# A change to a kernel

A Trainium2 kernel in Tile. Each change is traced through the code before it is run; then its result is given, and at the end why.

## The inputs

From the reference program:

~~~python
D_MODEL = 1024
BATCH = 1
SEQ = 256
DEPTH = 2
N_GROUPS = 4
GROUP = D_MODEL // N_GROUPS
CHUNK = 64
HGRN_HEADS = 4
GLA_HEADS = 4
GLA_KEY = GROUP // (2 * GLA_HEADS)
GLA_GATE_RANK = 16
GLA_GATE_NORM = 16.0
RWKV_HEADS = 4
RWKV_HEAD = GROUP // RWKV_HEADS
RWKV_DECAY_RANK = 64
RWKV_A_RANK = 64
RWKV_V_RANK = 32
RWKV_GATE_RANK = 160
RWKV_LNX_EPS = 64e-5
RET_HEADS = 4
RET_KEY = GROUP // RET_HEADS
ROPE_BASE = 10000.0
HGRN_COLS = (GROUP, GROUP, GROUP, GROUP)
GLA_COLS = (GLA_HEADS * GLA_KEY, GLA_HEADS * GLA_KEY, GROUP, GLA_GATE_RANK, GROUP)
RWKV_COLS = (GROUP, GROUP, GROUP, RWKV_DECAY_RANK, RWKV_A_RANK, RWKV_GATE_RANK)
RET_COLS = (GROUP, GROUP, GROUP, GROUP)
MIXER_COLS = (sum(HGRN_COLS), sum(GLA_COLS), sum(RWKV_COLS), sum(RET_COLS))
IN_COLS = sum(MIXER_COLS)
FFN_DENSE = 2816
N_EXPERTS = 8
TOP_K = 2
FFN_EXPERT = 1408
N_DENSE = (DEPTH + 1) // 2
N_MOE = DEPTH // 2
DN_ALPHA = (2.0 * DEPTH) ** 0.25
DN_BETA = (8.0 * DEPTH) ** -0.25
~~~

The reference program's inputs, by name, type and shape:

~~~text
x: float32 [1, 256, 1024]
positions: int32 [1, 256]
w_in: float32 [2, 1024, 3888]
w_out: float32 [2, 1024, 1024]
ln1_g: float32 [2, 1024]
ln1_b: float32 [2, 1024]
ln2_g: float32 [2, 1024]
ln2_b: float32 [2, 1024]
hgrn_lb_logits: float32 [2, 256]
hgrn_norm_g: float32 [2, 64]
gla_gate_w2: float32 [2, 16, 128]
gla_gate_b: float32 [2, 128]
gla_norm_g: float32 [2, 64]
rwkv_mu: float32 [2, 1056]
rwkv_w0: float32 [2, 256]
rwkv_w2: float32 [2, 64, 256]
rwkv_a0: float32 [2, 256]
rwkv_a2: float32 [2, 64, 256]
rwkv_g2: float32 [2, 160, 256]
rwkv_k_k: float32 [2, 256]
rwkv_k_a: float32 [2, 256]
rwkv_r_k: float32 [2, 4, 64]
rwkv_lnx_g: float32 [2, 256]
rwkv_lnx_b: float32 [2, 256]
rwkv_v0: float32 [1, 256]
rwkv_v1: float32 [1, 256, 32]
rwkv_v2: float32 [1, 32, 256]
ffn_w_gate: float32 [1, 1024, 2816]
ffn_w_up: float32 [1, 1024, 2816]
ffn_w_down: float32 [1, 2816, 1024]
moe_router: float32 [1, 1024, 8]
moe_w_gate: float32 [1, 8, 1024, 1408]
moe_w_up: float32 [1, 8, 1024, 1408]
moe_w_down: float32 [1, 8, 1408, 1024]
~~~

## The kernel

This version passes the check below. Parts that the changes do not touch are left out, as marked.

~~~python
import math
from contextlib import ExitStack, contextmanager
import numpy as np
import concourse.bass as bass
import concourse.tile as tile
from concourse import mybir
F32 = mybir.dt.float32
F32R = mybir.dt.float32r
U8 = mybir.dt.uint8
I32 = mybir.dt.int32
AF = mybir.ActivationFunctionType
OP = mybir.AluOpType
AX = mybir.AxisListType
PSUM = bass.MemoryType.PSUM
D = 1024
T = 256
KT = 8
HID = 2816
FE = 1408
NE = 8
ALPHA = 4.0 ** 0.25
LN_EPS = 1e-5
O_HGRN, O_GLA, O_RWKV, O_RET = 0, 1024, 1808, 2864
LEVELS = (1, 2, 4, 8, 16, 32, 64)
# ... lines 25 to 31 stand in the diff
HP, OUTK = 60, (6, 4, 0, 2)
TAIL, DT = 4, 4
WARM_NORM, WARM_LAST, WARM_ROUTE = 12, 24, 12
LATE = (0, 2)
FR, FI, FC, FH, FG = 2, 0, 2, 6, 1
def shape_constants():
# ... lines 38 to 57 left out
    same = (a // 64 == b // 64)
    blocks["cum"] = np.concatenate([(same & (a < b)), (same & (a <= b))], 1).astype(np.float32)
    blocks["ident"] = np.eye(128, dtype=np.float32)
    blocks["id64"] = np.concatenate([np.eye(64, dtype=np.float32)] * 2, 0)
    blocks["ones2"] = same.astype(np.float32)
# ... lines 63 to 66 left out
    blocks["rmask"] = np.concatenate([np.concatenate([even, even], 0), np.concatenate([odd, odd], 0)], 1)
    off = []
    for m in (16, 32):
        off.append(((j // (2 * m) == i // (2 * m)) & (j % (2 * m) < m) & (i % (2 * m) >= m)))
    off = np.concatenate(off, 1).astype(np.float32)
    blocks["off"] = np.concatenate([off, off], 0)
    swap = np.zeros((128, 128), np.float32)
    swap[t ^ 32, t] = 1.0
    blocks["swap"] = swap
    half = 32
    invf = (np.float32(10000.0) ** (-np.arange(half, dtype=np.float32) / np.float32(half))).astype(np.float32)
    col = np.zeros((128, 4), np.float32)
    col[:, 0] = invf[t % 32]
    col[:, 1] = np.where(t % 64 < 32, -1.0, 1.0)
    blocks["col"] = col
    lg = np.log(np.float32(1.0) - np.float32(2.0) ** (np.float32(-5.0) - np.arange(4, dtype=np.float32))).astype(np.float32)
# ... lines 83 to 85 left out
    blocks["ret"] = np.concatenate(dec, 1).astype(np.float32)
    blocks["before"] = (a < b).astype(np.float32) - 1024.0 * (a == b)
    e16 = np.eye(16, dtype=np.float32).reshape(1, 256)
    blocks["e16"] = np.broadcast_to(e16, (128, 256)).copy()
# ... lines 90 to 92 left out
    blocks["msk"] = np.concatenate([masks[m] for m in LEVELS], 1).astype(np.float32)
    off, cat, n = {}, [], 0
    for k, v in blocks.items():
        off[k] = (n, v.shape[1])
        n += v.shape[1]
        cat.append(v)
    return np.concatenate(cat, 1).astype(np.float32), off
CST, COFF = shape_constants()
class Build:
    def __init__(self, tc, I, out, ctx, dbg=None, stop=None, general=False):
        self.tc, self.nc, self.I, self.out, self.ctx = tc, tc.nc, I, out, ctx
        self.dbg, self.stop, self.general = dbg or {}, stop, general
        self.pool = lambda name, bufs=1, **k: ctx.enter_context(tc.tile_pool(name=name, bufs=bufs, **k))
    def act(self, out, in_, func=AF.Copy, **k):
        self.nc.scalar.activation(out=out, in_=in_, func=func, **k)
    def tt(self, out, a, b, op, eng=None):
        return (eng or self.nc.vector).tensor_tensor(out=out, in0=a, in1=b, op=op)
    def ts(self, out, a, s1, s2, op0, op1=None, eng=None):
        k = {"op1": op1} if op1 is not None else {}
        self.last_ts = (eng or self.nc.vector).tensor_scalar(out=out, in0=a, scalar1=s1, scalar2=s2, op0=op0, **k)
    def stt(self, out, a, s, b, op0, op1):
        self.nc.vector.scalar_tensor_tensor(out=out, in0=a, scalar=s, in1=b, op0=op0, op1=op1)
    def mm(self, out, lhsT, rhs, start, stop):
        return self.nc.tensor.matmul(out=out, lhsT=lhsT, rhs=rhs, start=start, stop=stop)
    def tr(self, out, in_, ident):
        self.nc.tensor.transpose(out, in_, ident)
# ... lines 119 to 122 left out
    def split(self, H, L, src, eng=None):
        self.act(H, src)
        self.tt(L, src, H.bitcast(F32), OP.subtract, eng)
# ... lines 126 to 128 left out
    def setup(self):
# ... lines 130 to 135 left out
        self.ident = self.main.tile([128, 128], F32, name="ident")
# ... lines 137 to 155 left out
        self.ps = {k: ctx.enter_context(self.tc.tile_pool(name="ps_" + k, bufs=b, space=PSUM, reuse_waits="tile")) for k, b in n.items()}
    def bank(self, k, n=None):
        return self.ps[k].tile([128, 512], F32, name=n or "bank_" + k, tag="bank_" + k)
    def acc(self, n=None):
        return self.bank("acc", n)
    def mx(self, n=None):
        return self.bank(self.side, n)
    def tmp(self, kb, shape, dt=F32, n=None):
        b = {"r": {2: T2R, 4: T4R, 8: 1}, "o": {2: T2O, 8: 2}}[self.side][kb]
        return self.mp.tile(shape, dt, name=n or f"t{kb}", tag=f"t{kb}", bufs=b)
    def t2(self, shape, dt=F32, n=None):
        return self.tmp(2, shape, dt, n)
    def keep_warm(self, n):
        b = self.acc()
        for _ in range(n):
# ... lines 171 to 182 left out
    def pieces(self, raw, n, pool=None, eng=None):
        nk, W = raw.shape[1], raw.shape[2]
        for k0 in range(0, nk, n):
            m = min(n, nk - k0)
            H, L = ((pool or self.hlp).tile([128, m, W], F32R, name=x, **({"bufs": DHL} if pool else {})) for x in ("wH", "wL"))
# ... lines 188 to 198 left out
        ps = [self.acc("Pws_ps1") for _ in ms]
# ... lines 200 to 209 left out
        ps = [self.acc("Pas_ps1") for _ in range(2)]
# ... lines 211 to 243 left out
    def between(self, n):
        if sum([self.step() for _ in range(n)]):
# ... lines 246 to 249 left out
    def down(self, w, nk, aH, aL, ps, done, order=None, pool=None):
# ... lines 251 to 253 left out
        for tt in range(2):
# ... lines 255 to 282 left out
    def to_xt(self, z, tt, scale=None, bias=None, bank="acc"):
        if tt == 0:
            self.XT = self.xtp.tile([128, KT, 2, T], F32R, name="XT")
        for k0 in (0, 4):
            p = self.bank(bank)
            if scale is not None:
                with self.tc.issue_after(self.last):
                    self.mm(p, bias, self.eye40[:, k0:k0 + 4, None].to_broadcast([40, 4, 128]), True, False)
            for k in range(4):
                c = slice((k0 + k) * 128, (k0 + k + 1) * 128)
                o = p[:, k * 128:(k + 1) * 128]
                if scale is None:
                    self.tr(o, z[:, tt, c], self.ident)
                else:
                    self.xt_last = self.mm(o, z[:, tt, c], scale, False, k == 3).ins
            src = p.rearrange("p (k t) -> p k t", k=4)
            H, L = (self.XT[:, k0:k0 + 4, x, tt * 128:(tt + 1) * 128] for x in range(2))
            self.act(H, src)
            self.tt(L, src, H.bitcast(F32), OP.subtract)
    def rstd(self, out, var, eps, pool):
        n = list(var.shape[1:])
        ve = pool.tile([128] + n, F32, name="rs_ve", bufs=2)
        self.ts(ve, var, float(eps), None, OP.add)
        self.last_ve = self.last_ts.ins
        self.last_pow = self.tt(out, ve, self.mhalf[:, 0:1].to_broadcast([128] + n), OP.pow, self.nc.gpsimd).ins
    def bcast(self, t, row):
        self.nc.scalar.dma_start(t, row.rearrange("(a n) -> a n", a=1).to_broadcast(list(t.shape)))
        return t
    def run(self):
        nc, tc, I = self.nc, self.tc, self.I
# ... lines 313 to 317 left out
        with tc.tile_pool(name="xt", bufs=1) as self.xtp:
            with tc.tile_pool(name="mc", bufs=1) as self.mcp, tc.tile_pool(name="raw", bufs=2 if self.general else RAWB) as self.rawp, \
# ... lines 320 to 325 left out
    def layer(self, l, res):
        nc, tc = self.nc, self.tc
        tile_pool = lambda c, name, **k: c.enter_context(tc.tile_pool(name=name, bufs=1, reuse_waits="tile", **k))
        with tc.tile_pool(name=f"lay{l}", bufs=1) as self.lp, ExitStack() as ctx:
            with ExitStack() as c2:
# ... lines 331 to 336 stand in the diff
                            self.to_xt(x0, tt)
                self.YT = self.lp.tile([128, KT, 2, T], F32R, name="YT")
                with tc.tile_pool(name=f"rw{l}", bufs=1, side=("left", "right")[l]) as self.rp, \
                        tc.tile_pool(name=f"ot{l}", bufs=1, side=("right", "left")[l]) as self.otp:
                    self.mixers(l)
# ... lines 342 to 357 left out
    def mixer_consts(self):
        nc, p = self.nc, self.mcp
        c = self.c
        def const(k, t=None):
            o, w = COFF[k]
# ... lines 363 to 385 stand in the diff
        C1, C2 = 6.28125, 0.0019350051879882812
        C3 = 2 * math.pi - C1 - C2
        for name, shift in (("cos", 0.25), ("sin", 0.0)):
            self.ts(n, ang, 1.0 / (2 * math.pi), shift, OP.mult, OP.add)
            self.ts(n, n, MAGIC, None, OP.add)
            self.ts(n, n, MAGIC, None, OP.subtract)
            self.stt(r, n, -C1, ang, OP.mult, OP.add)
            self.stt(r, n, -C2, r, OP.mult, OP.add)
            self.stt(r, n, -C3, r, OP.mult, OP.add)
# ... lines 395 to 401 stand in the diff
        src = {"mu": I["rwkv_mu"][l], "k_k": I["rwkv_k_k"][l], "k_a": I["rwkv_k_a"][l], "a0": I["rwkv_a0"][l],
               "r_k": I["rwkv_r_k"][l].rearrange("h n -> (h n)"), "lnx_g": I["rwkv_lnx_g"][l], "lnx_b": I["rwkv_lnx_b"][l]}
        if l == 1:
            src["v0"] = I["rwkv_v0"][0]
        total = sum(n for _, n in self.PROWS)
        rows = p.tile([total, 128], F32, name="prow")
        nc.vector.memset(rows, 0.0)
        at, o = {}, 0
        for k, n in self.PROWS:
            at[k] = o
# ... lines 412 to 418 left out
            o += n
        ps = self.mx("Plp_ps1")
        self.tr(ps[:, 0:total], rows, self.ident[0:total, 0:total])
        cols = p.tile([128, total], F32, name="pcol")
        nc.vector.tensor_copy(cols, ps[:, 0:total])
# ... lines 424 to 430 stand in the diff
        hd = 128 // hpt
        lfH, lfL = self.t2([128, 2, nt * 128], F32R, n="gl_lfH"), self.t2([128, 2, nt * 128], F32R, n="gl_lfL")
        self.split(lfH, lfL, lf)
        lev = c["lev"]
        S = self.tmp(8, [128, 3, hpt, nt, 128], n="gl_S")
        B = ((0, 0), (1, 1), (0, 1))
        todo = [(g, li) for li in range(-1, 7) for g in (0, 1)] + [(2, 7)]
        for a in range(nt):
            e = self.tmp(8, [128, 8, T], n="gl_e")
            for tt in range(2):
                for half in range(2):
# ... lines 442 to 447 left out
                    self.act(e[:, half * 4:half * 4 + 4, tt * 128:(tt + 1) * 128],
                             ps.rearrange("p (l t) -> p l t", l=4), AF.Exp)
            for li, m in enumerate(LEVELS + (128,)):
                ev = e[:, li, :].rearrange("p (b s m) -> p b s m", s=2, m=m)
                kv = kT[:, a, :].rearrange("p (b s m) -> p b s m", s=2, m=m)
                qv = qT[:, a, :].rearrange("p (b s m) -> p b s m", s=2, m=m)
                eng = nc.gpsimd if li % 3 == 2 else nc.vector
                self.tt(ev[:, :, 0, :], ev[:, :, 0, :], kv[:, :, 0, :], OP.mult, eng)
                self.tt(ev[:, :, 1, :], ev[:, :, 1, :], qv[:, :, 1, :], OP.mult, eng)
            for i0 in range(0, len(todo), 4):
                for s in range(hpt):
                    ps = self.mx("Pgl_ps2").rearrange("p (n i) -> p n i", i=128)
                    r = slice(s * hd, (s + 1) * hd)
                    for n, (g, li) in enumerate(todo[i0:i0 + 4]):
                        tj, ti = (slice(x * 128, x * 128 + 128) for x in B[g])
                        k_, q_ = (kT[r, a, tj], qT[r, a, ti]) if li < 0 else (e[r, li, tj], e[r, li, ti])
                        self.mm(ps[:, n, :], k_, q_, True, True)
                    for n, (g, li) in enumerate(todo[i0:i0 + 4]):
                        d, src = S[:, g, s, a], ps[:, n]
                        if li < 0:
                            self.tt(d, src, self.ident, OP.mult)
                        elif li == 7:
                            self.act(d, src)
                        else:
                            nc.vector.copy_predicated(out=d, mask=c["msk"][:, li * 128:(li + 1) * 128], data=src)
        for tt in range(2):
            ps = self.mx("Pgl_ps3")
            for h in range(4):
                v = slice(h * 64, (h + 1) * 64)
# ... lines 477 to 481 left out
    def head_norm(self, o, eps, centre, name):
        n = o.shape[1]
        p = self.mp
        sq = self.t2([128, n, 64], n="hn_sq")
        s = p.tile([128, 16], F32, name="hn_s", bufs=2)[:, 0:n]
        rs = p.tile([128, 16], F32, name="hn_rs", bufs=2)[:, 0:n]
        if centre:
            self.nc.vector.tensor_reduce(out=s, in_=o, axis=AX.X, op=OP.add)
            self.ts(s, s, 1.0 / 64, None, OP.mult)
            self.tt(o, o, s[:, :, None].to_broadcast([128, n, 64]), OP.subtract)
        self.act(sq, o, AF.Square)
        s2 = p.tile([128, 16], F32, name="hn_s2", bufs=2)[:, 0:n]
        self.nc.vector.tensor_reduce(out=s2, in_=sq, axis=AX.X, op=OP.add)
        self.ts(s2, s2, 1.0 / 64, None, OP.mult)
        self.rstd(rs, s2, eps, p)
        self.tt(o, o, rs[:, :, None].to_broadcast([128, n, 64]), OP.mult)
    def put_y(self, y, ct):
        ps = self.mx("Ppy_ps1")
        for a in range(2):
            for tt in range(2):
                self.tr(ps[:, a * 256 + tt * 128:a * 256 + tt * 128 + 128], y[:, tt, a * 128:(a + 1) * 128], self.ident)
        self.put_yt(ps, ct)
    def put_yt(self, ps, ct):
        v = ps.rearrange("p (a t) -> p a t", a=2)
        self.act(self.YT[:, ct:ct + 2, 0, :], v)
        self.tt(self.YT[:, ct:ct + 2, 1, :], v, self.YT[:, ct:ct + 2, 0, :].bitcast(F32), OP.subtract)
    def mixers(self, l):
        nc, I, c, p = self.nc, self.I, self.c, self.otp
# ... lines 510 to 521 left out
        def silu2(kind, ps):
            dst = proj(kind)
            for i, x in enumerate(ps):
                self.act(dst[:, i, :], x, AF.Tanh, scale=0.5)
# ... lines 526 to 549 left out
        for tt, x in enumerate(px):
            self.ts(xf[:, tt, :], x, -44.0, None, OP.max)
        return xf
    def hgrn(self, l, xf, qT, V, G):
        nc, I, c, p = self.nc, self.I, self.c, self.mp
# ... lines 555 to 557 left out
        self.act(e, xf, AF.Exp, scale=-1.0)
        self.act(s, e, AF.Ln, bias=1.0)
        self.act(e, s, AF.Exp, scale=-1.0)
# ... lines 561 to 564 left out
        else:
# ... lines 566 to 579 left out
            om = self.t2([128, 256], n="hg_om")
# ... lines 581 to 586 left out
        ps = self.mx("Phg_ps1")
# ... lines 588 to 600 left out
        self.ts(ng, ng, 0.5, None, OP.mult, eng=self.nc.gpsimd)
# ... lines 602 to 613 left out
        for tt in range(2):
# ... lines 615 to 624 left out
    def hgrn_scores(self, l, qT, kT, lf, V, o):
# ... lines 626 to 629 left out
        S = self.mp.tile([128, 3, 2, 2, 128], F32, name="lin_S")
        nc.gpsimd.memset(S[:, 0:2], 0.0)
        for a in range(2):
            E = self.mp.tile([128, 12, 128], F32, name="hg_E")
# ... lines 634 to 645 left out
            QD, KD = E[:, 4:10:5, :], E[:, 10:12, :]
            L16, L32, L64 = (E[:, n:n + 5:4, :] for n in (1, 2, 3))
            self.act(QD, d, AF.Exp)
            self.act(KD, d, AF.Exp, scale=-1.0)
# ... lines 650 to 660 left out
            self.tt(E[:, 0, :], E[:, 0, :], k[:, 0], OP.mult, nc.gpsimd)
            self.tt(E[:, 8, :], E[:, 8, :], q[:, 1], OP.mult, nc.gpsimd)
            for s in range(2):
                r = slice(64 * s, 64 * s + 64)
                p1, p2 = self.mx("Phs_p1p21"), self.mx("Phs_p1p21")
                with self.between(FH):
# ... lines 667 to 671 left out
                    self.mm(p2[:, 384:512], E[r, 0], E[r, 8], True, True)
                for n in range(2):
                    mk = c["msk"][:, None, n * 128:(n + 1) * 128].to_broadcast([128, 2, 128])
# ... lines 675 to 683 left out
    def gla_scores(self, l, qk, lf, V, o):
        nc, c = self.nc, self.c
        lfH, lfL = self.t2([128, 2, 128], F32R, n="gs_lfH"), self.t2([128, 2, 128], F32R, n="gs_lfL")
        self.split(lfH, lfL, lf)
        ps = self.mx("Pgs_ps1")
        for tt in range(2):
# ... lines 690 to 693 left out
        E = self.t2([128, 2, 256], n="gs_E")
        for x in range(2):
            for tt in range(2):
                self.act(E[:, x, tt * 128:(tt + 1) * 128], d[:, tt * 128:(tt + 1) * 128], AF.Exp,
                         scale=1.0 if x == tt else -1.0)
        qT, kT = qk()
        self.tt(E[:, 0, :], E[:, 0, :], kT[:, 0, :], OP.mult)
        self.tt(E[:, 1, :], E[:, 1, :], qT[:, 0, :], OP.mult)
        S = self.mp.tile([128, 3, 4, 128], F32, name="lin_S")
        nc.gpsimd.memset(S[:, 0:2], 0.0)
        for h in range(4):
            r = slice(32 * h, 32 * h + 32)
            ps = self.mx("Pgs_ps2")
            with self.between(FG):
                self.mm(ps[:, 0:256], E[r, 0, 0:128], E[r, 1, :], True, True)
                self.mm(ps[:, 256:384], E[r, 0, 128:256], E[r, 1, 128:256], True, True)
            d = ps.rearrange("p (t x) -> p t x", t=2)[:, :, 0:128]
            nc.vector.copy_predicated(out=S[:, 0:2, h, :], mask=c["msk"][:, None, 256:384].to_broadcast([128, 2, 128]), data=d)
            self.act(S[:, 2, h, :], ps[:, 128:256])
        self.put_out(lambda g, h: S[:, g, h, :], V(), o)
    def gla(self, l, glr, qk, V, G):
        nc, I, c, p = self.nc, self.I, self.c, self.mp
# ... lines 716 to 719 left out
        for tt in range(2):
# ... lines 721 to 725 left out
        self.act(a, a, AF.Exp, scale=-1.0)
        self.act(a, a, AF.Ln, bias=1.0)
        lf = self.t2([128, 2, 128], n="ga_lf")
        self.stt(lf, x, 0.0, a, OP.min, OP.subtract)
        self.ts(lf, lf, 1.0 / 16.0, None, OP.mult)
        o = self.t2([128, 2, 256], n="ga_o")
        if self.general:
            self.gated_linear(1, *qk(), lf, V(), o)
        else:
            self.gla_scores(l, qk, lf, V, o)
        self.dump(f"gla_o{l}", o)
# ... lines 737 to 744 stand in the diff
        for i in range(2):
            x = qk(i)
            ps = self.mx("Prt_ps1").rearrange("p (a t) -> p a t", a=2)
            for a in range(2):
                self.mm(ps[:, a, :], c["swap"], x[:, a, :], True, True)
            v = self.t2([128, 2, T], n="rt_v")
# ... lines 751 to 755 left out
        dec = c["ret"].rearrange("p (a s i) -> p s a i", a=2, s=2)
        S0 = [self.t2([128, 2, 256], n="rt_S0") for _ in range(2)]
        S1 = [self.t2([128, 2, 128], n="rt_S1") for _ in range(2)]
        for s in range(2):
            P = slice(64 * s, 64 * s + 64)
# ... lines 761 to 769 left out
        for tt in range(2):
            ps = self.mx("Prt_ps4")
            for h in range(4):
                v = slice(h * 64, (h + 1) * 64)
# ... lines 774 to 778 left out
        self.head_norm(o.rearrange("p t (h v) -> p (t h) v", v=64), LN_EPS, True, "rn")
        self.stt(o, o, 0.5, G(), OP.mult, OP.mult)
        self.dump(f"yd{l}", o)
        self.put_y(o, 6)
    def invert16(self, Z, Y, X):
        ve = self.nc.vector
        ve.tensor_copy(Y.rearrange("p a b -> p (a b)"), self.c["e16"][0:64])
        yf, zf = (t.rearrange("p a b -> p (a b)") for t in (Y, Z))
        ve.tensor_copy(yf[:, 1:256:34], zf[:, 1:256:34])
        for m in (2, 4, 8):
            n = 16 // (2 * m)
            G = self.t2([64, n * m * m], n="iv_G")
            tmp = self.t2([64, n * m, m, m], n="iv_tmp") if n * m ** 3 <= 512 else None
            gv = G.rearrange("p (n j i) -> p n j i", n=n, j=m)
            tv = tmp.rearrange("p (n j) i k -> p n j i k", n=n)
            for x in range(n):
                a, b = slice(2 * m * x, 2 * m * x + m), slice(2 * m * x + m, 2 * m * x + 2 * m)
                self.tt(tv[:, x], Z[:, a, b][:, :, None, :].to_broadcast([64, m, m, m]),
                        Y[:, b, b].rearrange("p k i -> p i k")[:, None, :, :].to_broadcast([64, m, m, m]), OP.mult)
            ve.tensor_reduce(out=G, in_=tmp.rearrange("p a i k -> p (a i) k"), axis=AX.X, op=OP.add)
            for x in range(n):
                a, b = slice(2 * m * x, 2 * m * x + m), slice(2 * m * x + m, 2 * m * x + 2 * m)
                self.tt(tv[:, x], Y[:, a, a][:, :, None, :].to_broadcast([64, m, m, m]),
                        gv[:, x].rearrange("p k i -> p i k")[:, None, :, :].to_broadcast([64, m, m, m]), OP.mult)
            for x in range(n):
                a, b = slice(2 * m * x, 2 * m * x + m), slice(2 * m * x + m, 2 * m * x + 2 * m)
                ve.tensor_reduce(out=Y[:, a, b], in_=tv[:, x], axis=AX.X, op=OP.add)
        ve.tensor_copy(X, Y.rearrange("p a b -> p b a"))
    def rwkv_columns(self, l, ci, glr):
        nc, W = self.nc, self.I["w_in"][l]
        c0 = O_RWKV + 256 * ci
        if ci < 4:
            ps, m = self.ws(W, [(c0, c0 + 256)], first=l == 0 and ci == 3), 128
        else:
            ps, m = self.ws(W, [(c0, c0 + 32), (O_GLA + 512, O_GLA + 528)], (48,)), 32
            nc.vector.tensor_copy(glr[32:48, :], ps[0][32:48, :])
        if ci == 3:
# ... lines 816 to 831 stand in the diff
        gp, ve = nc.gpsimd, nc.vector
        col = lambda ci: self.rwkv_columns(l, ci, glr)
        lr = col(3)
        pc = self.pc
        k2 = col(1)
# ... lines 837 to 839 left out
        ve.memset(TW[64:96, :], 1.0)
        self.act(TW[0:64, :], lr[0:64, 0, :], AF.Tanh)
# ... lines 842 to 844 left out
        a2 = p.tile([128, 256], F32, name="rw_a2")
        nc.scalar.dma_start(a2[64:128, :], I["rwkv_a2"][l])
        lw = self.t2([128, 2, 256], n="rw_lw")
        ps = self.mx("Prw_ps1").rearrange("p (t c) -> p t c", t=2)
        for tt in range(2):
# ... lines 850 to 870 stand in the diff
                q = ps[:, tt * 256:(tt + 1) * 256]
# ... lines 872 to 917 stand in the diff
            pss = [self.mx("Prw_pss1") for _ in range(2)]
            for s in range(2):
                P = slice(64 * s, 64 * s + 64)
                with self.between(FR):
                    for cc in range(2):
# ... lines 923 to 930 stand in the diff
                        rm[:, s, None, :].to_broadcast([128, 4, 128]), OP.mult)
        n8 = lambda t: t.rearrange("p (n i) -> p n i", i=64)
        AT = self.t2([128, 8, 64], n="rw_AT")
        for s in range(2):
            P = slice(64 * s, 64 * s + 64)
            ve.tensor_copy(AT[P], S[P, s, :, :, 64 * s:64 * s + 64].rearrange("p c a i -> p (c a) i"))
        XY = p.tile([128, 2, 8, 64], F32, name="rw_XY")
        gp.memset(XY, 0.0)
# ... lines 939 to 941 left out
        nc.sync.dma_start(d1, AT.rearrange("p n i -> p (n i)"))
        place = [(b, slice(16 * b, 16 * b + 16), 16 * (b % 4)) for b in range(8)]
        for b, P, o in place:
# ... lines 945 to 948 left out
        for b, P, o in place:
            nc.sync.dma_start(XY[P].rearrange("p x n i -> p (x n) i")[:, :, o:o + 16], d2[b].rearrange("x n (j i) -> j (x n) i", j=16))
        X, Y = XY[:, 0], XY[:, 1]
        v2 = col(2)
        if l == 0:
            nc.sync.dma_start(self.vd, v2.rearrange("p a t -> p (a t)"))
        else:
# ... lines 956 to 963 left out
            ve.tensor_copy(vl, ps[0:32, 0:256])
            v0h = p.tile([128, 2], F32, name="rw_v0h")
            self.ts(v0h, pc["v0"], 0.5, None, OP.mult)
# ... lines 967 to 970 left out
            for a in range(2):
                self.act(sv[:, a, :], ps[:, a, :], AF.Tanh, scale=0.5, bias=v0h[:, a:a + 1])
            self.ts(sv, sv, 0.5, 0.5, OP.mult, OP.add)
            dv = self.t2([128, 2, T], n="rw_dv")
            nc.sync.dma_start(dv.rearrange("p a t -> p (a t)"), self.vd)
            self.tt(dv, dv, v2, OP.subtract)
            self.tt(dv, dv, sv, OP.mult)
            self.tt(v2, v2, dv, OP.add)
        UV = self.tmp(4, [128, 2, 4, 2, 64], n="rw_UV")
        ps = self.mx("Prw_ps7").rearrange("p (c a v) -> p c a v", c=4, a=2)
        for ch in range(4):
            with self.between(FR):
                for a in range(2):
                    for s in range(2):
                        P, Q = slice(64 * s, 64 * s + 64), slice(64 - 64 * s, 128 - 64 * s)
                        self.mm(ps[Q, ch, a, :], v2[P, a, ch * 64:(ch + 1) * 64], self.ident[P, P], True, True)
        for s in range(2):
            Q = slice(64 - 64 * s, 128 - 64 * s)
            ve.tensor_copy(UV[Q, s], ps[Q])
        RVO = self.tmp(4, [128, 2, 4, 2, 64], n="rw_RVO")
        pss = [self.mx("Prw_pss2") for _ in range(2)]
        for ch in range(4):
            with self.between(FR):
                for a in range(2):
                    for s in range(2):
                        Q = slice(64 - 64 * s, 128 - 64 * s)
                        self.mm(pss[s][:, (ch * 2 + a) * 64:(ch * 2 + a + 1) * 64], S[Q, s, ch, a, :], UV[Q, s, ch, a, :], True, True)
        for s in range(2):
            self.act(RVO[:, s].rearrange("p c a v -> p (c a v)"), pss[s])
        BKT = self.tmp(4, [128, 4, 2, 128], n="rw_BKT")
        for h in range(2):
            ps = self.mx("Prw_ps8")
# ... lines 1003 to 1009 stand in the diff
        nc.scalar.dma_start(g2[0:32, 1, :], I["rwkv_g2"][l, 128:160, :])
        SG = self.t2([128, 2, T], n="rw_SG")
        tail = col(4)
        self.act(SG[:, 0, :], lr[:, 1, :], AF.Tanh, scale=0.5)
        self.act(SG[0:32, 1, :], tail[0:32, 0, :], AF.Tanh, scale=0.5)
        self.ts(SG[:, 0, :], SG[:, 0, :], 0.5, 0.5, OP.mult, OP.add)
        self.ts(SG[0:32, 1, :], SG[0:32, 1, :], 0.5, 0.5, OP.mult, OP.add)
# ... lines 1017 to 1022 left out
        for a in range(2):
            self.ts(rkb[:, a, :], c["ones2"], pc["r_k"][:, a:a + 1], None, OP.mult, eng=gp)
        pb = a2v(self.mx("Prw_bonus"))
        for a in range(2):
            self.mm(pb[:, a], rkb[:, a, :], rk[:, a, :], True, True)
        W1 = self.t2([128, 2, T], n="rw_W1")
        G1 = self.t2([128, 2, T], n="rw_G1")
        for a in range(2):
            self.act(G1[:, a], pg[:, a], scale=pc["lnx_g"][:, a:a + 1])
        self.tt(W1, pb, v2, OP.mult)
        for a in range(2):
            self.stt(W1[:, a], W1[:, a], pc["lnx_b"][:, a:a + 1], pg[:, a], OP.add, OP.mult)
        off = c["off"].rearrange("p (l i) -> p l i", i=64)
# ... lines 1036 to 1042 stand in the diff
                    for s in range(2):
                        P = slice(64 * s, 64 * s + 64)
                        self.mm(ps[P, n * 64:(n + 1) * 64], Ao[P, n, :], X[P, n, :], True, True)
            Pn = self.t2([128, 8, 64], n="rw_Pn")
            self.tt(Pn, n8(ps), idb, OP.add)
            if m == 16:
                ps = self.mx("Prw_ps12")
                with self.between(FI):
                    for n in range(8):
                        for s in range(2):
                            P = slice(64 * s, 64 * s + 64)
# ... lines 1054 to 1057 left out
            with self.between(FI):
                for n in range(8):
                    for s in range(2):
                        P = slice(64 * s, 64 * s + 64)
                        self.mm(ps[P, n * 64:(n + 1) * 64], Pn[P, n, :], Y[P, n, :], True, True)
            Y = self.t2([128, 8, 64], n="rw_Y")
            ve.tensor_copy(Y, n8(ps))
        OC = self.t2([128, 4, 2, 64], n="rw_OC")
        ST = None
        for ch in range(4):
            RO = self.t2([128, 2, 2, 64], n="rw_RO")
            if ST is None:
                src = RVO[:, :, ch]
            else:
                pss = [self.mx("Prw_pss3") for _ in range(2)]
                with self.between(FC):
# ... lines 1074 to 1080 stand in the diff
                src = RO
            pu = self.mx("Prw_pu1")
            with self.between(FC):
                for a in range(2):
                    for s in range(2):
                        P = slice(64 * s, 64 * s + 64)
                        self.mm(pu[P, a * 64:(a + 1) * 64], Y[P, ch * 2 + a, :], src[P, s, a, :], True, True)
            for s in range(2):
                P = slice(64 * s, 64 * s + 64)
                ve.tensor_copy(UV[P, s, ch].rearrange("p a v -> p (a v)"), pu[P, 0:128])
            if ch < 3:
                pst = self.mx("Prw_pst1")
                with self.between(FC):
                    for a in range(2):
                        for s in range(2):
                            P = slice(64 * s, 64 * s + 64)
                            self.mm(pst[P, a * 64:(a + 1) * 64], BKT[:, ch, a, P], UV[:, s, ch, a, :], True, True)
                new = self.t2([128, 2, 64], n="rw_new")
                pv = pst[:, 0:128].rearrange("p (a v) -> p a v", a=2)
                if ST is None:
                    self.tt(new, pv, we[:, :, ch:ch + 1].to_broadcast([128, 2, 64]), OP.mult)
                else:
                    self.tt(new, pv, ST, OP.add)
                    self.tt(new, new, we[:, :, ch:ch + 1].to_broadcast([128, 2, 64]), OP.mult)
                ST = new
            po = self.mx("Prw_po1")
            for a in range(2):
                for s in range(2):
                    P, Q = slice(64 * s, 64 * s + 64), slice(64 - 64 * s, 128 - 64 * s)
                    self.mm(po[Q, a * 64:(a + 1) * 64], S[P, s, ch, a, 64 - 64 * s:128 - 64 * s], UV[P, s, ch, a, :], True, True)
            for s in range(2):
                Q = slice(64 - 64 * s, 128 - 64 * s)
                self.tt(OC[Q, ch].rearrange("p a v -> p (a v)"), po[Q, 0:128],
# ... lines 1114 to 1117 left out
        ps = self.mx("Prw_ps14")
        for ch in range(4):
            for a in range(2):
                for s in range(2):
                    P, Q = slice(64 * s, 64 * s + 64), slice(64 - 64 * s, 128 - 64 * s)
                    self.mm(ps[P, a * 256 + ch * 64:a * 256 + ch * 64 + 64], OC[Q, ch, a, :], self.ident[Q, Q], True, True)
# ... lines 1124 to 1127 left out
    def out_proj(self, l, res):
        nc, I, p = self.nc, self.I, self.op
# ... lines 1130 to 1133 left out
        ps = [[self.bank(k) for _ in range(2)] for k in ("acc", "r")]
# ... lines 1135 to 1137 left out
    def bias_rows(self, b, name):
        p = self.lp
        row, HL = p.tile([40, 128], F32, name="ln_row_" + name), p.tile([40, 128], F32R, name="ln_HL_" + name)
# ... lines 1141 to 1144 left out
        self.tt(HL[32:40, :], row[32:40, :], HL[32:40, :].bitcast(F32), OP.subtract, self.nc.gpsimd)
# ... lines 1146 to 1149 left out
    HALVES = (slice(0, 512), slice(512, 1024))
# ... lines 1151 to 1155 left out
    def centred(self, src, r, tt, p, gb, dg=None):
# ... lines 1157 to 1160 left out
        for nh, d in enumerate(self.HALVES):
            if nh and dg is not None:
                self.ts(dg, self.ident, rs, None, OP.mult)
            self.stt(r[:, tt, d], src(nh), mv[:, 0:1], gb[0][:, d], OP.subtract, OP.mult)
        return rs
    def residual(self, w, nk, aH, aL, ps, p, gb, order=None, pool=None, warm=None):
# ... lines 1167 to 1174 left out
        for tt in range(2):
# ... lines 1176 to 1178 left out
        nc, I, p = self.nc, self.I, self.fp
# ... lines 1180 to 1192 left out
        ps = [[f() for _ in range(2)] for f in (self.acc, self.mx)]
# ... lines 1194 to 1196 left out
    def moe_ahead(self, tile_pool):
        nc, I = self.nc, self.I
        self.erawp = self.ctx.enter_context(self.tc.tile_pool(name="eraw", bufs=4 if self.general else ERAW, side="right", reuse_waits="tile"))
# ... lines 1200 to 1211 left out
        nc, I, tc = self.nc, self.I, self.tc
# ... lines 1213 to 1222 left out
        row = lambda v: v.rearrange("(a n) -> a n", a=1).to_broadcast([128, D])
# ... lines 1224 to 1228 left out
        for tt in range(2):
# ... lines 1230 to 1243 left out
    def route(self):
        nc, I, p, c = self.nc, self.I, self.ep, self.c
        ve = nc.vector
        self.hH = p.tile([128, 2, D], F32R, name="e_hH")
        self.hL = p.tile([128, 2, D], F32R, name="e_hL")
        for tt in range(2):
# ... lines 1250 to 1252 left out
        ps = self.acc("Pmr_ps1")
        for tt in range(2):
# ... lines 1255 to 1270 left out
        ve.copy_predicated(out=ge.rearrange("p t a b -> p t (a b)"), mask=self.later[:, None, :].to_broadcast([128, 2, NE * NE]),
                           data=gt.rearrange("p t a b -> p t (a b)"))
# ... lines 1273 to 1275 left out
        ps = self.mx("Pmr_ps2")
# ... lines 1277 to 1281 left out
        self.pos = p.tile([128, 2, NE], F32, name="e_pos")
# ... lines 1283 to 1311 left out
        for tt in range(2):
# ... lines 1313 to 1328 left out
        ps = self.mx("Pmg_ps1")
# ... lines 1330 to 1335 left out
        nc, I, p = self.nc, self.I, self.ep
# ... lines 1337 to 1427 left out
def build(tc, I, out, dbg=None, stop=None, general=False):
# ... lines 1429 to 1457 left out
~~~

## The check

Each version is built for the chip and then run in the instruction-level simulator with its race detector on. The run must end, and the outputs must be finite and agree with the reference within bounds. A version can fail by a data race, a semaphore race, a deadlock, NaN or inf, wrong values, a read of memory that it has not written, or a refusal by the build. The simulator fills memory that was never written with NaN and refuses most reads of bytes that still belong to an earlier tile. Tile gives a tile its slot at its first write; tiles of one tag take their slots in the order in which the code first writes them, while other ready work may be reordered; a deadlock over slots is found when the kernel is built. The race detector takes semaphore waits and drains, with what follows from them, as order. Queue order serves between TensorE's matmuls and transposes, except in the row-tile case below; on another engine it does not order a compute instruction's write after an earlier compute instruction's read, whatever the distance. It also counts as data races, when nothing orders them, two engines on one PSUM bank and 32-partition quadrant, reads included; two matmuls from different row tiles of one tiling mode into one bank and quadrant; and two Pool instructions in which different Q7 cores both read or both write the same 16 partitions, the cores being counted from each operand's start partition. A wait on an engine's compute instruction covers its earlier compute instructions. Most reads of SBUF or PSUM bytes last written under another tensor's name are refused, padding included.

## Change 1, to the kernel above

~~~diff
--- before.py
+++ after.py
@@ -25,7 +25,7 @@
 RANGE = 40.0
 ACC, MXR, MXO = 3, 2, 3
 PK, HLB, RAWB, PB = 3, 3, 3, dict(q=4, v=3, g=3)
-T2R, T4R, T2O = 10, 5, 6
+T2R, T4R, T2O = 8, 3, 6
 ERAW, EHL, DHL = 9, 4, 4
 MK, MD = 4, 2
 ORDER = "rhg"
@@ -331,6 +331,7 @@
                 self.banks(c2, acc=ACC, r=MXR, o=MXO)
                 if l == 0:
                     with tc.tile_pool(name="x0", bufs=1) as p:
+                        self.rotary_tables(p)
                         x0 = p.tile([128, 2, D], F32, name="x0")
                         for tt in range(2):
                             nc.sync.dma_start(x0[:, tt, :], res[0][:, tt, :])
@@ -363,23 +364,25 @@
             t = p.tile([128, w], F32, name="c_" + k) if t is None else t
             nc.scalar.dma_start(t, self.I["cst"][:, o:o + w])
             return t
-        for k in ("id64", "ones2", "rmask", "off", "swap", "col", "ret", "e16"):
+        for k in ("ones2", "rmask", "e16", "id64", "off", "swap", "ret"):
             c[k] = const(k)
+        stage = lambda k: self.tmp(8 if self.general else 4, [128, COFF[k][1]], n="mc_" + k)
         for k in ("cum", "lev") if self.general else ("cum", "hl"):
             c[k] = p.tile([128, COFF[k][1]], F32R, name=f"c_{k}R")
-            nc.gpsimd.tensor_copy(c[k], const(k, self.tmp(8, [128, COFF[k][1]], n="mc_x")))
+            nc.gpsimd.tensor_copy(c[k], const(k, stage(k)))
         k = "msk" if self.general else "fm"
         c["msk"] = p.tile([128, COFF[k][1]], U8, name="c_mskU")
-        nc.gpsimd.tensor_copy(c["msk"], const(k, self.tmp(8, [128, COFF[k][1]], n="mc_x")))
-    def rotary_tables(self):
+        nc.gpsimd.tensor_copy(c["msk"], const(k, stage(k)))
+    def rotary_tables(self, tmp):
         nc, p, c = self.nc, self.mcp, self.c
-        pos = self.t2([128, T], I32, n="ro_pos")
+        col = p.tile([128, 4], F32, name="c_col")
+        o, w = COFF["col"]
+        nc.scalar.dma_start(col, self.I["cst"][:, o:o + w])
+        pos = tmp.tile([128, T], I32, name="ro_pos")
         nc.scalar.dma_start(pos, self.I["positions"].to_broadcast([128, T]))
-        ang = self.t2([128, T], n="ro_ang")
+        ang, n, r = (tmp.tile([128, T], F32, name="ro_" + x) for x in ("ang", "n", "r"))
         nc.vector.tensor_copy(ang, pos)
-        self.ts(ang, ang, c["col"][:, 0:1], None, OP.mult)
-        n = self.t2([128, T], n="ro_n")
-        r = self.t2([128, T], n="ro_r")
+        self.ts(ang, ang, col[:, 0:1], None, OP.mult)
         c["cos"] = p.tile([128, T], F32, name="cosT")
         c["sin"] = p.tile([128, T], F32, name="sinT")
         MAGIC = 12582912.0
@@ -395,7 +398,7 @@
             self.ts(r, r, shift * 2 * math.pi, 3.1415925, OP.add, OP.min)
             self.ts(r, r, -3.1415925, None, OP.max)
             self.act(c[name], r, AF.Sin)
-        self.ts(c["sin"], c["sin"], c["col"][:, 1:2], None, OP.mult)
+        self.ts(c["sin"], c["sin"], col[:, 1:2], None, OP.mult)
     PROWS = (("mu", 9), ("k_k", 2), ("k_a", 2), ("a0", 2), ("r_k", 2), ("v0", 2), ("lnx_g", 2), ("lnx_b", 2))
     def layer_params(self, l):
         nc, I, p = self.nc, self.I, self.lp
@@ -424,7 +427,14 @@
         self.b1 = self.bias_rows(I["ln1_b"][l], "1")
         if l == 0:
             self.b2 = self.bias_rows(I["ln2_b"][0], "2")
-        self.pc = {k: cols[:, at[k]:at[k] + n] for k, n in self.PROWS}
+        pc = self.pc = {k: cols[:, at[k]:at[k] + n] for k, n in self.PROWS}
+        small = p.tile([128, 17], F32, name="psmall")
+        self.om, pc["nkk"], pc["a0h"], pc["kah"], pc["kar"] = (small[:, a:b] for a, b in ((0, 9), (9, 11), (11, 13), (13, 15), (15, 17)))
+        self.ts(self.om, pc["mu"], -1.0, 1.0, OP.mult, OP.add)
+        self.ts(pc["nkk"], pc["k_k"], -1.0, None, OP.mult)
+        self.ts(pc["a0h"], pc["a0"], 0.5, None, OP.mult)
+        self.ts(pc["kah"], pc["k_a"], 0.5, None, OP.mult)
+        self.ts(pc["kar"], pc["k_a"], -0.5, 1.0, OP.mult, OP.add)
     def gated_linear(self, nt, qT, kT, lf, V, o):
         nc, c = self.nc, self.c
         hpt = 4 // nt
@@ -737,8 +747,6 @@
         self.gated_norm(o, I["gla_norm_g"][l], G(), 2)
     def retnet(self, l, qk, V, G):
         nc, c = self.nc, self.c
-        if l == 0:
-            self.rotary_tables()
         cb = c["cos"][:, None, :].to_broadcast([128, 2, T])
         sb = c["sin"][:, None, :].to_broadcast([128, 2, T])
         rot = []
@@ -816,16 +824,13 @@
             self.layer_params(l)
         mu = self.pc["mu"]
         n = len(ps)
-        pr = self.tmp(4, [128, 2, T + 1], n="rc_pr")
-        nc.gpsimd.memset(pr[:, :, 0:1], 0.0)
-        for j in range(n):
-            self.act(pr[0:m, j, 1:T + 1], ps[j][0:m, :])
-        d = self.t2([128, 2, T], n="rc_d")
-        self.tt(d[0:m, 0:n, :], pr[0:m, 0:n, 0:T], pr[0:m, 0:n, 1:T + 1], OP.subtract, nc.gpsimd)
+        sh = self.t2([128, 2, T], n="rc_sh")
+        nc.gpsimd.memset(sh[:, :, 0:1], 0.0)
         x = self.t2([128, 2, T], n="rc_x")
         for j in range(n):
             g = 2 * ci + j
-            self.stt(x[0:m, j, :], d[0:m, j, :], mu[0:m, g:g + 1], pr[0:m, j, 1:T + 1], OP.mult, OP.add)
+            self.act(sh[0:m, j, 1:T], ps[j][0:m, 0:T - 1], scale=mu[0:m, g:g + 1])
+            self.stt(x[0:m, j, :], ps[j][0:m, :], self.om[0:m, g:g + 1], sh[0:m, j, :], OP.mult, OP.add)
         return x
     def rwkv(self, l, glr):
         nc, I, c, p = self.nc, self.I, self.c, self.mp
@@ -850,21 +855,37 @@
             self.mm(ps[:, tt, :], TW[0:65, tt * 128:(tt + 1) * 128], w2[0:65, :], True, True)
         self.act(lw, ps, AF.Tanh, scale=0.5)
         kd = 0.5 * math.exp(-0.5)
-        self.ts(lw, lw, -kd, -kd, OP.mult, OP.add)
         lwH = self.t2([128, 2, 256], F32R, n="rw_lwH")
         lwL = self.t2([128, 2, 256], F32R, n="rw_lwL")
-        self.split(lwH, lwL, lw)
-        a0h = p.tile([128, 2], F32, name="rw_a0h")
-        self.ts(a0h, pc["a0"], 0.5, None, OP.mult)
+        self.act(lwH, lw, AF.Identity, bias=1.0)
+        self.stt(lwL, lw, 1.0, lwH.bitcast(F32), OP.add, OP.subtract)
         A = self.t2([128, 2, T], n="rw_A")
         ps = self.mx("Prw_ps2").rearrange("p (a t) -> p a t", a=2)
         for a in range(2):
             self.mm(ps[:, a, :], a2[64:128, a * 128:(a + 1) * 128], lr[64:128, 0, :], True, True)
         for a in range(2):
-            self.act(A[:, a, :], ps[:, a, :], AF.Tanh, scale=0.5, bias=a0h[:, a:a + 1])
-        self.ts(A, A, 0.5, 0.5, OP.mult, OP.add)
-        r2 = col(0)
-        E = self.tmp(8, [128, 2, 3, T], n="rw_E")
+            self.act(A[:, a, :], ps[:, a, :], AF.Tanh, scale=0.5, bias=pc["a0h"][:, a:a + 1])
+        sq = self.t2([128, 2, T], n="rw_sq")
+        for a in range(2):
+            self.act(sq[:, a, :], k2[:, a, :], AF.Square, scale=pc["k_k"][:, a:a + 1])
+        ps = self.mx("Prw_ps4")
+        self.mm(ps, c["ones2"], sq.rearrange("p a t -> p (a t)"), True, True)
+        rn = self.t2([128, 2, T], n="rw_rn")
+        rf = rn.rearrange("p a t -> p (a t)")
+        self.ts(rf, ps, 1e-24, 65536.0, OP.max, OP.mult)
+        self.act(rf, rf, AF.Ln)
+        b8 = p.tile([128, 1], F32, name="rw_b8")
+        ve.memset(b8, 8.0 * math.log(2.0))
+        self.act(rf, rf, AF.Exp, scale=-0.5, bias=b8)
+        kk = self.t2([128, 2, T], n="rw_kk")
+        for a in range(2):
+            self.stt(kk[:, a, :], k2[:, a, :], pc["nkk"][:, a:a + 1], rn[:, a, :], OP.mult, OP.mult)
+        ka = self.t2([128, 2, T], n="rw_ka")
+        self.stt(ka, A, 1.0, kk, OP.add, OP.mult)
+        for a in range(2):
+            self.act(A[:, a, :], A[:, a, :], AF.Identity, scale=pc["kah"][:, a:a + 1], bias=pc["kar"][:, a:a + 1])
+        self.tt(k2, k2, A, OP.mult)
+        E = self.tmp(8, [128, 3, 2, T], n="rw_E")
         for a in range(2):
             ps = self.mx("Prw_ps3")
             for tt in range(2):
@@ -872,46 +893,23 @@
                 self.mm(q, lwH[:, tt, a * 128:(a + 1) * 128], c["cum"], True, False)
                 self.mm(q, lwL[:, tt, a * 128:(a + 1) * 128], c["cum"], False, True)
             v = ps.rearrange("p (t x i) -> p x t i", t=2, x=2)
-            self.act(E[:, a, 0:2, :].rearrange("p x (t i) -> p x t i", t=2), v, AF.Exp)
-            self.act(E[:, a, 2, :].rearrange("p (t i) -> p t i", t=2), v[:, 1], AF.Exp, scale=-1.0)
-        kk = self.t2([128, 2, T], n="rw_kk")
-        for a in range(2):
-            self.ts(kk[:, a, :], k2[:, a, :], pc["k_k"][:, a:a + 1], None, OP.mult)
-        sq = self.t2([128, 2, T], n="rw_sq")
-        self.act(sq, kk, AF.Square)
-        ps = self.mx("Prw_ps4")
-        self.mm(ps, c["ones2"], sq.rearrange("p a t -> p (a t)"), True, True)
-        rn = self.t2([128, 512], n="rw_rn")
-        self.ts(rn, ps, 1e-24, 65536.0, OP.max, OP.mult)
-        self.act(rn, rn, AF.Ln)
-        b8 = p.tile([128, 1], F32, name="rw_b8")
-        ve.memset(b8, 8.0 * math.log(2.0))
-        self.act(rn, rn, AF.Exp, scale=-0.5, bias=b8)
-        self.stt(kk, kk, -1.0, rn.rearrange("p (a t) -> p a t", a=2), OP.mult, OP.mult)
-        ka = self.t2([128, 2, T], n="rw_ka")
-        self.stt(ka, kk, -1.0, A, OP.mult, OP.mult)
-        k1 = p.tile([128, 2], F32, name="rw_k1")
-        self.ts(k1, pc["k_a"], -1.0, 1.0, OP.mult, OP.add)
-        for a in range(2):
-            self.ts(A[:, a, :], A[:, a, :], pc["k_a"][:, a:a + 1], k1[:, a:a + 1], OP.mult, OP.add)
-        self.tt(k2, k2, A, OP.mult)
+            self.act(E[:, 0:2, a, :].rearrange("p x (t i) -> p x t i", t=2), v, AF.Exp, scale=-kd)
+            self.act(E[:, 2, a, :].rearrange("p (t i) -> p t i", t=2), v[:, 1], AF.Exp, scale=kd)
+        BK = p.tile([128, 8, 3, 64], F32, name="rw_BK")
+        AR = p.tile([128, 8, 3, 64], F32, name="rw_AR")
+        f3 = lambda t: t.rearrange("p a (c t) -> p (a c) t", c=4)
+        self.tt(AR[:, :, 0], f3(kk), f3(E[:, 0]), OP.mult)
+        self.act(AR[64:128, :, 2], AR[64:128, :, 0])
+        self.stt(BK[:, :, 0], f3(ka), -0.5, f3(E[:, 2]), OP.mult, OP.mult)
+        self.act(BK[64:128, :, 2], BK[64:128, :, 0])
+        self.tt(BK[:, :, 1], f3(k2), f3(E[:, 2]), OP.mult)
+        r2 = col(0)
+        self.tt(AR[:, :, 1], f3(r2), f3(E[:, 1]), OP.mult)
         rk = self.t2([128, 2, T], n="rw_rk")
-        self.tt(rk, r2, k2, OP.mult, gp)
-        BK = self.tmp(4, [128, 2, 4, 2, 64], n="rw_BK")
-        AR = self.tmp(4, [128, 2, 4, 2, 64], n="rw_AR")
-        for s in range(2):
-            P = slice(64 * s, 64 * s + 64)
-            ch = lambda t: t[P].rearrange("p a (c t) -> p (a c) t", c=4)
-            bk = BK[P].rearrange("p a c s t -> p (a c) s t")
-            ar = AR[P].rearrange("p a c s t -> p (a c) s t")
-            ein, eex, einv = (E[P, :, x, :].rearrange("p a (c t) -> p a c t", c=4) for x in (1, 0, 2))
-            f4 = lambda t: t[P].rearrange("p a (c t) -> p a c t", c=4)
-            self.tt(BK[P, :, :, s, :], f4(ka), einv, OP.mult)
-            self.tt(BK[P, :, :, 1 - s, :], f4(k2), einv, OP.mult, gp)
-            self.tt(AR[P, :, :, s, :], f4(kk), eex, OP.mult)
-            self.tt(AR[P, :, :, 1 - s, :], f4(r2), ein, OP.mult, gp)
+        self.tt(rk, r2, k2, OP.mult)
+        pair = lambda t, P, a, ch: t[P, a * 4 + ch, P.start // 64:P.start // 64 + 2, :].rearrange("p s t -> p (s t)")
         we = p.tile([128, 2, 4], F32, name="rw_we")
-        gp.tensor_copy(we, E[:, :, 1, :].rearrange("p a (c t) -> p a c t", c=4)[:, :, :, 63])
+        gp.tensor_copy(we, E[:, 1].rearrange("p a (c t) -> p a c t", c=4)[:, :, :, 63])
         S = self.tmp(8, [128, 2, 4, 2, 128], n="rw_S")
         rm = c["rmask"].rearrange("p (s i) -> p s i", s=2)
         for cp in range(2):
@@ -923,8 +921,7 @@
                         for a in range(2):
                             ch = 2 * cp + cc
                             o = (cc * 2 + a) * 128
-                            self.mm(pss[s][:, o:o + 128], BK[P, a, ch].rearrange("p s t -> p (s t)"),
-                                    AR[P, a, ch].rearrange("p s t -> p (s t)"), True, True)
+                            self.mm(pss[s][:, o:o + 128], pair(BK, P, a, ch), pair(AR, P, a, ch), True, True)
             for s in range(2):
                 self.tt(S[:, s, 2 * cp:2 * cp + 2].rearrange("p c a i -> p (c a) i"),
                         pss[s].rearrange("p (n i) -> p n i", i=128),
@@ -1003,7 +1000,10 @@
             with self.between(FR):
                 for n in range(4):
                     ch, a = 2 * h + n // 2, n % 2
-                    self.tr(ps[:, n * 128:(n + 1) * 128], BK[:, a, ch].rearrange("p s t -> p (s t)"), self.ident)
+                    for s in range(2):
+                        P = slice(64 * s, 64 * s + 64)
+                        o = n * 128 + s * 64
+                        self.mm(ps[:, o:o + 64], pair(BK, P, a, ch), self.ident[P, P], True, True)
             self.act(BKT[:, 2 * h:2 * h + 2].rearrange("p c a i -> p (c a i)"), ps)
         g2 = p.tile([128, 2, 256], F32, name="rw_g2")
         nc.scalar.dma_start(g2[:, 0, :], I["rwkv_g2"][l, 0:128, :])
@@ -1036,7 +1036,7 @@
         idb = c["id64"][:, None, :].to_broadcast([128, 8, 64])
         for li, m in enumerate((16, 32)):
             Ao = self.t2([128, 8, 64], n="rw_Ao")
-            self.tt(Ao, AT, off[:, li, None, :].to_broadcast([128, 8, 64]), OP.mult, gp)
+            self.tt(Ao, AT, off[:, li, None, :].to_broadcast([128, 8, 64]), OP.mult)
             ps = self.mx("Prw_ps11")
             with self.between(FI):
                 for n in range(8):
@@ -1074,7 +1074,7 @@
                     for s in range(2):
                         P = slice(64 * s, 64 * s + 64)
                         for a in range(2):
-                            self.mm(pss[s][:, a * 64:(a + 1) * 64], AR[P, a, ch].rearrange("p s t -> p (s t)"), ST[P, a, :], True, True)
+                            self.mm(pss[s][:, a * 64:(a + 1) * 64], pair(AR, P, a, ch), ST[P, a, :], True, True)
                 for s in range(2):
                     self.tt(RO[:, s].rearrange("p a v -> p (a v)"), pss[s][:, 0:128],
                             RVO[:, s, ch].rearrange("p a v -> p (a v)"), OP.add)
~~~

### Trace

1. Hunks in order.
- H1: T2R 10→8, T4R 5→3 (slots of tags t2 and t4, side "r").
- H2, H3, H4, H6: `rotary_tables` moves from `retnet` into the x0 pool. The tile of `col` is now allocated and loaded there too. Constant staging goes through `tmp(4, ...)` in the non-general build.
- H5: `psmall` holds om, nkk, a0h, kah, kar.
- H7: the token shift reads PSUM `ps[j]` from ScalarE and VectorE. `pr` (t4) and `d` go; `sh` (t2) comes.
- H8: -kd moves into the Exp scale. The kk/ka block moves ahead of E, E becomes [128, 3, 2, T], BK and AR become [128, 8, 3, 64] under their own names, and `col(0)` moves later.
- H9, H12: score and state matmuls read `pair(...)`.
- H10: the BKT transpose becomes two matmuls per n into `ps` ("Prw_ps8").
- H11: `Ao` moves from Pool to VectorE.

2. H10, run by hand. `ps = self.mx("Prw_ps8")` is one tile of [128, 512] fp32, 2048 bytes per partition, one bank. The new line is `self.mm(ps[:, o:o + 64], pair(BK, P, a, ch), self.ident[P, P], True, True)`.
- h=0, n=0, s=0: operands on partitions 0-63, lhsT [64, 128], output columns 0-63 on partitions 0-127.
- n=0, s=1: operands on partitions 64-127, output columns 64-127 on partitions 0-127.
- n=2: o = 256 and 320. Last trip, h=1, n=3: ch=3, a=1, o = 384 and 448.

The Trainium skill, "TensorE: Matmul & The Clock Gate", takes the row position from the start partition of lhsT and rhs. So s=0 is row tile 0 and s=1 is row tile 64, both of size 64×128. Both write all four quadrants of one bank.

3. Does anything order the s=0 and s=1 matmuls? They write disjoint columns and neither reads the other's output, so no data dependency joins them. They are adjacent in the inner loop. `self.between(FR)` wraps the whole n loop, and its body is partly left out; no printed line puts a wait between s=0 and s=1. Tile gives two TensorE instructions on one bank of one tile queue order only, and the check does not accept queue order across row tiles of one tiling mode that write one bank and quadrant. The Trainium skill, "PSUM — Partial Sum Buffer", states that different row tiles must not access one bank at once and that disjoint columns still collide. The removed `self.tr` used all 128 rows, a single tile, so it had no such pair. The other 64-row loops with 128-partition outputs take `pss[s]`, one bank per row tile. Loops such as `ps[P, n * 64:...]` separate the tiles by quadrant. H10 does neither: this is a PSUM bank conflict, eight matmuls alternating in each bank.

4. H10 values. The old output was BKT[(s' t), c]. The new s block gives pair.T times a 64×64 identity, rows (s' t) and columns 64s..64s+63, which is the same matrix. `start=True` clears bits and leaves data, and nothing accumulates there. The values are unchanged.

5. `pair` layout. For P.start=0 it takes slots 0:2; for P.start=64 it takes slots 1:3.
- Old s=0 order was (ka, k2) in BK and (kk, r2) in AR, matching slots 0, 1.
- Old s=1 order was (k2, ka) and (r2, kk), matching slot 1 and slot 2, which `self.act(BK[64:128, :, 2], BK[64:128, :, 0])` and its AR twin fill.
- Slot 2 on partitions 0-63 is never written. The readers in H9, H10 and H12 with P=0:64 stop at slot 1, so it stays unread.
- Index `a * 4 + ch` agrees with `(a c)` in `f3`. E[:, x] is 512 contiguous elements, so `(a c)` merges.

6. H8 arithmetic. lwH+lwL = tanh+1, and Exp with scale -kd gives the old exp(cum(-kd·tanh - kd)); the inverse takes +kd. With A = tanh, sigma = 0.5(A+1). `kk` = -k·k_k·rn as before. `ka` = (A+1)·kk, and times -0.5 it is -kk·sigma, the old `ka`. The gate is 0.5·k_a·A + 1 - 0.5·k_a = sigma·k_a + 1 - k_a. `ka` reads A and `kk` reads k2 before the lines that overwrite them, and Tile tracks both write-after-read pairs. `rk` uses the scaled k2 as before.

7. H7. x[t] = ps[t]·(1-mu) + mu·ps[t-1], with `sh[:, :, 0:1]` set to zero by the memset, equal to the old mix. Do ScalarE and VectorE meet on `ps[j]`? The `stt` reads `sh[0:m, j, :]`, which the `act` writes, so it waits for that `act`. For ci<4 the two j use separate banks. For ci=4, n=1 and m=32, and the `glr` copy reads partitions 32-47, another quadrant, as it did beside the old `act`. `stt` has one PSUM tensor input, which is legal. `self.om` is written in `layer_params`, called under `if ci == 3:` ahead of these lines, and `col(3)` comes first.

8. H1, t4. Side "r" now holds UV, RVO and BKT, all live through the chunk loop: three tiles, three slots. The old count added BK and AR for five, with `pr` transient. The staging tiles are short-lived. Which side is set when `mixer_consts` runs is left out; side "o" has no key 4.

9. H1, t2 with 8 slots.
- At `col(0)`: lr (read until SG), k2, kk, ka, sh, x make six; lw, lwH, lwL, sq, rn and A have had their last reads written earlier.
- At `ka`: lr, k2, lwH, lwL, A, kk, ka make seven, with TW eight if it is a t2 tile.
- Near W1: AT, v2, rk, W1, G1, SG make six, plus rkb if tagged. The allocations of TW, rkb and the invert16 operands are left out, so the peak cannot be formed, and a slot deadlock is not shown by the printed lines.

10. Rotary tables and space. `self.mcp` opens in `run` ahead of the layers, `col` is loaded inside the function, and pos, ang, n, r have separate names. Nothing is read unwritten. BK and AR add 2×6144 bytes; t2 and t4 give up about 4 KiB and 8 KiB; staging may leave t8 unchanged. The x0 pool grows by 4 KiB for a short time. The widths of "hl" and "fm" are left out. H11 puts two SBUF inputs starting at partition 0 on VectorE, which is legal.

11. Ranking. A slot deadlock or a build refusal would come earlier, but both rest on lines left out (steps 8 to 10). The arithmetic and the first writes close in steps 4 to 7. The conflict in steps 2 and 3 is on printed lines and independent of schedule: row tiles 0 and 64 write one bank and quadrant with only queue order. The forecast is a data race at "Prw_ps8" in layer 0, h=0, n=0.

Verdict before the run: it fails with a data race (chance of passing: 6 in 100).

### Result

The version failed with a data race.

~~~text
PsumBankConflict: PSUM bank conflict (core 0): PE WRITE(Prw_ps8_930) and the earlier PE WRITE(Prw_ps8_930) both use PSUM bank 4, partitions 0-31, and nothing orders them: the earlier instruction is PE instruction #436 and engine PE is only synchronized with PE instructions through #429. PSUM collision: two Tensor Engine matmuls from different row tiles (stationary operands at SBUF partitions 0 and 64, tiling mode 64x128) write the same PSUM bank quadrant (partitions 0-127 and 0-127) without ordering. The PE array runs different row tiles of one tiling mode concurrently; on trn2 this is NRT error 1004 (PSUM_COLLISION) at 4 or more fp32 columns per matmul and silently wrong sums at 1-2 columns.
Prior Instruction I-954 :  PE Matmult wait:S[Activation_49]>=64 out=[dt.float32@Prw_ps8_930_set:[[512, 128], [1, 64]]] in=[dt.float32@ident_64_set:[[128, 64], [1, 64]], dt.float32@rw_BK_449_set:[[1536, 64], [1, 128]]] start_tensor_calc=True stop_tensor_calc=True tile_size=(64, 128) tile_position=(0, 0) 
Current Instruction I-955 :  PE Matmult out=[dt.float32@Prw_ps8_930_set+64:[[512, 128], [1, 64]]] in=[dt.float32@ident_64_set+8256:[[128, 64], [1, 64]], dt.float32@rw_BK_449_set+98368:[[1536, 64], [1, 128]]] start_tensor_calc=True stop_tensor_calc=True tile_size=(64, 128) tile_position=(64, 0) 
~~~

## Trying a fix

Steps 2 and 3 found it: I-954 (tile_position (0, 0)) and I-955 (tile_position (64, 0)) are s=0 and s=1 of h=0, n=0, writing columns 0-63 and 64-127 of "Prw_ps8", bank 4. The repair gives each row tile its own PSUM tile.

~~~diff
--- before.py
+++ after.py
@@ -996,14 +996,11 @@
             self.act(RVO[:, s].rearrange("p c a v -> p (c a v)"), pss[s])
         BKT = self.tmp(4, [128, 4, 2, 128], n="rw_BKT")
-        for h in range(2):
+        for s in range(2):
+            P = slice(64 * s, 64 * s + 64)
             ps = self.mx("Prw_ps8")
             with self.between(FR):
-                for n in range(4):
-                    ch, a = 2 * h + n // 2, n % 2
-                    for s in range(2):
-                        P = slice(64 * s, 64 * s + 64)
-                        o = n * 128 + s * 64
-                        self.mm(ps[:, o:o + 64], pair(BK, P, a, ch), self.ident[P, P], True, True)
-            self.act(BKT[:, 2 * h:2 * h + 2].rearrange("p c a i -> p (c a i)"), ps)
+                for n in range(8):
+                    self.mm(ps[:, n * 64:(n + 1) * 64], pair(BK, P, n % 2, n // 2), self.ident[P, P], True, True)
+            self.act(BKT[:, :, :, P].rearrange("p c a i -> p (c a) i"), n8(ps))
         g2 = p.tile([128, 2, 256], F32, name="rw_g2")
         nc.scalar.dma_start(g2[:, 0, :], I["rwkv_g2"][l, 0:128, :])
~~~

Each bank now takes eight matmuls from one row tile, 8 x 64 = 512 columns, still two banks and sixteen matmuls. Index n = 2 * ch + a matches the merged (c a) of BKT, and columns P keep the old matrix. Reuse of a bank waits for its ScalarE reader. H9 and H12 already use pss[s]. The remaining risk is a later fault, in values or ordering, that this stop hid; the build itself already succeeded. Chance of passing: 85 in 100.

The patched version passed the check.

The pass confirms that one PSUM tile per row tile removes the unordered pair, and that the new copies restore the BKT layout; the patched version was not run on a chip. The patch cures the fault. It gives up the alternation of the s=0 and s=1 matmuls: all eight of s=0 now precede those of s=1. The printed lines show no other place to mend.

## Why change 1 failed

The rule comes from the message and from the Trainium skill, "PSUM — Partial Sum Buffer": different row tiles of one tiling mode may not write one bank and quadrant at once, disjoint columns do not help, and software must synchronize them. Before the change `self.tr` used all 128 rows in that bank, a single row tile.

On a chip these 64-column matmuls fall under the skill's measured case, error 1004 at 4 or more fp32 columns (not run).

The trace in hindsight. The forecast was right. Steps 2 and 3 decided it.

Two side statements are false, and the forecast rests on neither. Step 9 counts `kk` and `ka` as live at `col(0)`, but their last printed reads, into slot 0 of AR and of BK, stand before `r2 = col(0)`, so the printed count there is four. In the same way the last printed read of TW precedes `ka`, and those of SG, `rkb` and `rk` precede W1. Step 3 says that the other 64-row loops with 128-partition outputs take `pss[s]`; `hgrn_scores` instead takes new banks `p1, p2` for each s, which also keeps the row tiles apart.

Steps 8 to 10 left the slot peak, the side during `mixer_consts` and the space total open, because the deciding lines are left out. The kernel built and ran to I-955, which rules out a slot deadlock and a refusal. The patched version differs only in the BKT loop, so in the simulator it also confirms the arithmetic and first writes of steps 5 to 7; of step 4 it shares only the products, since the loop that step 4 describes was replaced. Step 3 rested partly on the left-out body of `between`; I-955 shows no wait.

To carry over. When a full-height transpose or matmul is split into matmuls on partition slices such as 0-63 and 64-127, check each pair of row tiles for a shared PSUM bank and quadrant with no wait that orders the two. Disjoint columns do not separate them; a separate bank per row tile or disjoint output quadrants does.
